# A change to a kernel

A Trainium2 kernel in Tile. Each change is traced through the code before it is run; then its result is given, and at the end why.

## The inputs

From the reference program:

~~~python
D_MODEL = 1024
BATCH = 1
SEQ = 2048
DEPTH = 2
CHUNK = 64
TM_HEAD = 64
TM_WIDTH = D_MODEL // 2
TM_HEADS = TM_WIDTH // TM_HEAD
TM_DECAY_RANK = 64
TM_AICL_RANK = 64
TM_LN_EPS = 64e-5
SC_WIDTH = D_MODEL // 2
SC_KERNEL = 3
CF_WIDTH = D_MODEL // 2
CF_KERNEL = 31
SSD_HEAD = 64
SSD_WIDTH = D_MODEL // 2
SSD_HEADS = SSD_WIDTH // SSD_HEAD
SSD_STATE = 128
SSD_GROUPS = 2
SSD_HPG = SSD_HEADS // SSD_GROUPS
SSD_CONV = 4
SSD_XBC = SSD_WIDTH + 2 * SSD_GROUPS * SSD_STATE
TM_COLS = 4 * TM_WIDTH + TM_DECAY_RANK + TM_AICL_RANK
SC_COLS = 4 * SC_WIDTH
EVEN_COLS = TM_COLS + SC_COLS
CF_COLS = 3 * CF_WIDTH
SSD_COLS = SSD_WIDTH + SSD_XBC + SSD_HEADS
ODD_COLS = CF_COLS + SSD_COLS
NORM_EPS = 1e-6
kernel_name = "hybrid_rwkv7_shortconv_conformer_ssd_trunk"
_first_inputs = setup_inputs
_narrow_inputs = setup_inputs
~~~

The reference program's inputs, by name, type and shape:

~~~text
x: float32 [1, 2048, 1024]
c: float32 [1, 1024]
ada_w: float32 [2, 1024, 3072]
ada_b: float32 [2, 3072]
norm_pre: float32 [2, 1024]
norm_post: float32 [2, 1024]
ev_w_in: float32 [1, 1024, 4224]
ev_w_out: float32 [1, 1024, 1024]
tm_mu: float32 [1, 2176]
tm_w0: float32 [1, 512]
tm_w2: float32 [1, 64, 512]
tm_a0: float32 [1, 512]
tm_a2: float32 [1, 64, 512]
tm_k_k: float32 [1, 8, 64]
tm_k_a: float32 [1, 8, 64]
tm_r_k: float32 [1, 8, 64]
tm_lnx_g: float32 [1, 512]
tm_lnx_b: float32 [1, 512]
sc_conv_w: float32 [1, 3, 512]
od_w_in: float32 [1, 1024, 3080]
od_w_out: float32 [1, 1024, 1024]
cf_conv_w: float32 [1, 31, 512]
cf_conv_b: float32 [1, 512]
cf_ln_g: float32 [1, 512]
cf_ln_b: float32 [1, 512]
ssd_conv_w: float32 [1, 4, 1024]
ssd_conv_b: float32 [1, 1024]
ssd_dt_bias: float32 [1, 8]
ssd_a_log: float32 [1, 8]
ssd_d: float32 [1, 8]
ssd_norm_g: float32 [1, 512]
~~~

## The kernel

This version passes the check below. Parts that the changes do not touch are left out, as marked.

~~~python
from contextlib import ExitStack
import numpy as np
import concourse.bass as bass
import concourse.tile as tile
from concourse import mybir
from concourse._compat import with_exitstack
F32 = mybir.dt.float32
F32R = mybir.dt.float32r
BF16 = mybir.dt.bfloat16
AF = mybir.ActivationFunctionType
ALU = mybir.AluOpType
AX = mybir.AxisListType
PSUM = bass.MemoryType.PSUM
DRAM = bass.MemoryType.DRAM
P = 128
D = 1024
KT = D // P
HALF = 1024
BL = 512
CH = 64
# ... lines 21 to 27 stand in the diff
_OFF = {}
_n = 0
for _name, _w in _COLS:
    _OFF[_name] = (_n, _n + _w)
    _n += _w
NCOL = _n
_CONST = [("ident", 128), ("maskbd", 128), ("onesbd", 128), ("tri", 128), ("parity", 2), ("xinit", 512)]
# ... lines 35 to 40 left out
def host_constants():
    c = np.zeros((P, NCONST + 512), np.float32)
    i = np.arange(P)
    c[:, slice(*_COFF["ident"])] = np.eye(P)
    s, t = i[:, None] % CH, np.arange(CH)[None, :]
    c[:, slice(*_COFF["maskbd"])] = np.concatenate([s < t, s <= t], 1)
    c[:, slice(*_COFF["onesbd"])] = i[:, None] // CH == i[None, :] // CH
    c[:, slice(*_COFF["tri"])] = i[:, None] <= i[None, :]
    dup = (i % 32) // 16
    c[:, slice(*_COFF["parity"])] = dup[:, None] == np.arange(2)[None, :]
    x = np.zeros((P, 16, 32), np.float32)
    for j in range(16):
        x[i, j, 2 * j + dup] = 1.0
    c[:, slice(*_COFF["xinit"])] = x.reshape(P, 512)
    return c
class Job:
    def __init__(self, load, evac, pre=None, mm=None):
        self.load, self.evac, self.pre, self.mm = load, evac, pre, mm
class Trunk:
# ... lines 60 to 66 stand in the diff
        self.act = pool("act", 2)
        self.wp = pool("wp", 4)
        self.xp = pool("xp", 4)
        self.small = pool("small", 3)
        self.pp = pool("pp", 3, space=PSUM)
        self.tr = pool("tr", 2, space=PSUM)
# ... lines 73 to 89 stand in the diff
    def cst(self, name):
        lo, hi = _COFF[name]
        return self.cc[:, lo:hi]
    def setup(self):
        nc, I = self.nc, self.I
        self.cp = self.const.tile([P, NCOL], F32, name="cp")
        nc.sync.dma_start(out=self.cp, in_=I["cols"])
# ... lines 97 to 103 stand in the diff
            n[0] += w
            return d[:, n[0] - w:n[0]]
        V = nc.vector
        self.omu = take(17)
        V.tensor_scalar(out=self.omu, in0=self.col("mu"), scalar1=-1.0, scalar2=1.0, op0=ALU.mult, op1=ALU.add)
        self.hw0, self.ha0 = take(4), take(4)
        V.tensor_scalar(out=self.hw0, in0=self.col("w0"), scalar1=0.5, scalar2=None, op0=ALU.mult)
        V.tensor_scalar(out=self.ha0, in0=self.col("a0"), scalar1=0.5, scalar2=None, op0=ALU.mult)
        self.hka, self.omhka = take(4), take(4)
        V.tensor_scalar(out=self.hka, in0=self.col("k_a"), scalar1=0.5, scalar2=None, op0=ALU.mult)
        V.tensor_scalar(out=self.omhka, in0=self.col("k_a"), scalar1=-0.5, scalar2=1.0, op0=ALU.mult, op1=ALU.add)
        self.nkk = take(4)
        V.tensor_scalar(out=self.nkk, in0=self.col("k_k"), scalar1=-1.0, scalar2=None, op0=ALU.mult)
        self.lnxg8 = take(4)
        V.tensor_scalar(out=self.lnxg8, in0=self.col("lnx_g"), scalar1=8.0, scalar2=None, op0=ALU.mult)
        self.hsdb = take(8)
        V.tensor_scalar(out=self.hsdb, in0=self.col("sd_b"), scalar1=0.5, scalar2=None, op0=ALU.mult)
        self.hcfg, self.hcflb = take(4), take(4)
        V.tensor_scalar(out=self.hcfg, in0=self.col("cf_g"), scalar1=0.5, scalar2=None, op0=ALU.mult)
        V.tensor_scalar(out=self.hcflb, in0=self.col("cf_lb"), scalar1=0.5, scalar2=None, op0=ALU.mult)
        self.carry = self.const.tile([P, 17 + 8], F32, name="carry")
        V.memset(self.carry, 0.0)
        self.ones = self.const.tile([P, P], F32, name="ones")
# ... lines 127 to 162 stand in the diff
        gp = self.const.tile([P, D], F32, name="gp")
        for hb in range(2):
            ps = self.tr.tile([P, BL], F32, name="tr")
# ... lines 166 to 172 stand in the diff
        return r
    def split(self, hi, lo, raw, eng=None):
        self.nc.scalar.copy(out=hi, in_=raw)
        (eng or self.nc.gpsimd).tensor_tensor(out=lo, in0=raw, in1=hi.bitcast(F32), op=ALU.subtract)
    def load_w(self, src, eng=None):
        r = self.raw(src)
        w = []
        for z in range(2):
            t = self.wp.tile([P, 2, BL], F32R, name="w")
            self.split(t[:, 0], t[:, 1], r[:, z * BL:(z + 1) * BL], eng)
            w.append(t)
        return lambda i, k: w[k // 4][:, i, (k % 4) * P:(k % 4 + 1) * P]
    def proj(self, ps, w, a):
        n = 0
        for k in range(KT):
            for i, j in ((0, 0), (0, 1), (1, 0)):
                self.nc.tensor.matmul(ps, lhsT=w(i, k), rhs=a[:, j, k * BL:(k + 1) * BL],
                                      start=(k == 0 and i + j == 0), stop=(k == KT - 1 and i == 1))
# ... lines 191 to 292 stand in the diff
        p = self.st
        self.SC = p.tile([P, 16, 2, P], F32, name="SC")
        self.AR = p.tile([P, 16, P], F32, name="AR")
        self.BKT = p.tile([P, 16, 2, CH], F32, name="BKT")
        self.UV = p.tile([P, 16, 2, CH], F32, name="UV")
        self.scal = p.tile([P, 16, 2], F32, name="scal")
# ... lines 299 to 309 left out
    def mixed(self, ps, ti, tag, bufs=1):
        nc = self.nc
        q = self.t.tile([P, BL + 1], F32, name="q", bufs=2)
        nc.scalar.activation(out=q[:, 1:BL + 1], in_=ps, func=AF.Copy, scale=self.col("mu", ti, ti + 1))
        nc.gpsimd.tensor_copy(q[:, 0:1], self.carry[:, ti:ti + 1])
        nc.gpsimd.tensor_copy(self.carry[:, ti:ti + 1], q[:, BL:BL + 1])
# ... lines 316 to 322 stand in the diff
        def evac_wda(bl, ps):
            self.wda[bl] = self.mixed(ps, 16, "wda", 2)
            A.activation(out=self.wda[bl][0:64], in_=self.wda[bl][0:64], func=AF.Tanh)
        jobs = [Job(W(16), evac_wda)]
# ... lines 327 to 333 stand in the diff
        t = self.t
        mult, add = ALU.mult, ALU.add
        R = (slice(0, 64), slice(64, 128))
        mask = self.cst("maskbd")
        pc = slice(p, p + 1)
        c3 = lambda ap: ap.rearrange("p (c t) -> p c t", t=CH)
        Pt, PI, E, kf, BK, bv, sg = ([None, None] for _ in range(7))
        cs = [slice(0, 8), slice(8, 16)]
        w2 = [None]
        def decay(bl):
            if bl == 0:
                w2[0] = t.tile([P, P], F32, name="w2a2")
                nc.sync.dma_start(out=w2[0], in_=self.I["w2a2"][:, p * P:(p + 1) * P])
            ps = self.tr.tile([P, BL], F32, name="tr")
            TE.matmul(ps, lhsT=w2[0][R[0]], rhs=self.wda[bl][R[0]], start=True, stop=True)
            lw = t.tile([P, BL], F32, name="tA")
            A.activation(out=lw, in_=ps, func=AF.Tanh, scale=0.5, bias=self.hw0[:, pc])
            V.tensor_scalar(out=lw, in0=lw, scalar1=-DECAY, scalar2=-DECAY, op0=mult, op1=add)
            V.tensor_tensor_scan(out=lw, data0=self.reset, data1=lw, initial=0.0, op0=mult, op1=add)
            ps = self.tr.tile([P, BL], F32, name="tr")
            TE.matmul(ps, lhsT=w2[0][R[1]], rhs=self.wda[bl][R[1]], start=True, stop=True)
            th = t.tile([P, BL], F32, name="tD", bufs=2)
            A.activation(out=th, in_=ps, func=AF.Tanh, scale=0.5, bias=self.ha0[:, pc])
            pt = t.tile([P, 8, CH + 1], F32, name="tP", bufs=2)
# ... lines 358 to 360 left out
            A.activation(out=pi, in_=lw, func=AF.Exp, scale=-1.0)
# ... lines 362 to 365 left out
        def evac_k(bl, ps):
            while self.chain_done < (bl + 1) * 8:
                self.tick()
# ... lines 369 to 373 left out
            bk = BK[bl] = t.tile([P, 8, P], F32, name="BK", bufs=2)
# ... lines 375 to 379 left out
            self.bg.append(norm(bl, kap))
        def norm(bl, kap):
            ps = self.tr.tile([P, 4, 2, CH], F32, name="tr")
            for q in range(4):
                TE.transpose(out=ps[:, q].rearrange("p r n -> p (r n)"), in_=kap[:, q * P:(q + 1) * P], identity=self.ident)
            yield
            sq = t.tile([P, 4, 2, CH], F32, name="tA")
            A.activation(out=sq, in_=ps, func=AF.Square)
            ss = self.small.tile([P, 4, 2], F32, name="kss")
            V.tensor_reduce(out=ss, in_=sq, axis=AX.X, op=add)
            V.tensor_scalar(out=ss, in0=ss, scalar1=1e-24, scalar2=None, op0=ALU.max)
            V.reciprocal(out=ss, in_=ss)
            for r in range(2):
                for par in range(2):
                    V.tensor_scalar(out=self.scal[R[1 - r], bl * 8 + par:bl * 8 + 8:2, r], in0=ss[R[par], :, r],
                                    scalar1=-0.5, scalar2=None, op0=mult)
            yield
        def evac_r(bl, ps):
            rm = self.mixed(ps, p, "tG", 2)
            V.tensor_tensor(out=self.AR[:, cs[bl], CH:P], in0=c3(rm), in1=Pt[bl][:, :, 1:CH + 1], op=mult)
            V.scalar_tensor_tensor(out=kf[bl], in0=rm, scalar=self.col("r_k", p, p + 1), in1=kf[bl], op0=mult, op1=mult)
            self.bg.append(scores(bl))
        def scores(bl):
            for c4 in range(2):
                pss = []
                for r in range(2):
                    ps = self.tr.tile([P, 4, P], F32, name="tr")
                    pss.append(ps)
                for c in range(4):
                    for r in range(2):
                        TE.matmul(pss[r][:, c], lhsT=BK[bl][R[r], c4 * 4 + c], rhs=self.AR[R[r], bl * 8 + c4 * 4 + c], start=True, stop=True)
# ... lines 411 to 417 left out
            pss = []
            for r in range(2):
                ps = self.tr.tile([P, 8, CH], F32, name="tr")
# ... lines 421 to 436 left out
            ps = self.tr.tile([P, BL], F32, name="tr")
# ... lines 438 to 441 left out
            ps = self.tr.tile([P, 4, 2, CH], F32, name="tr")
# ... lines 443 to 451 left out
            th = t.tile([P, BL], F32, name="tA")
# ... lines 453 to 457 left out
        for bl in range(2):
# ... lines 459 to 463 left out
    def inverse(self):
        nc = self.nc
        V, A, TE = nc.vector, nc.scalar, nc.tensor
# ... lines 467 to 469 left out
        mult, add = ALU.mult, ALU.add
        TT = t.tile([P, 32, 32], F32, name="BK", bufs=2)
        quad = [(1 - q // 2, q % 2, slice(q * 32, q * 32 + 32)) for q in range(4)]
        for hd, blk, rows in quad:
            src = SC[rows, :, hd, blk * 32:blk * 32 + 32].rearrange("p c t -> p t c").unsqueeze(2).broadcast_to([32, 32, 2, 16])
# ... lines 475 to 489 left out
        XF = t.tile([P, 32, 16, 2], F32, name="BK", bufs=2)
        V.tensor_tensor(out=XF, in0=X.rearrange("p j t -> p t j").unsqueeze(3).broadcast_to([P, 32, 16, 2]),
                        in1=self.cst("parity").unsqueeze(1).unsqueeze(1).broadcast_to([P, 32, 16, 2]), op=mult)
        XT = t.tile([P, 32, 2, 16], F32, name="BK", bufs=2)
        V.transpose(out=XT, in_=XF)
# ... lines 495 to 500 left out
        ps = self.tr.tile([P, 16, 32], F32, name="tr")
# ... lines 502 to 507 left out
        ps = self.tr.tile([P, 16, 32], F32, name="tr")
# ... lines 509 to 514 left out
    def wkv_chunk(self, p, c, yp):
        nc = self.nc
        V, A, G, TE = nc.vector, nc.scalar, nc.gpsimd, nc.tensor
        SC, AR, UV, BKT = self.SC, self.AR, self.UV, self.BKT
# ... lines 519 to 523 left out
        zp = self.ch.tile([P, CH], F32, name="ch")
# ... lines 525 to 530 left out
        up = self.ch.tile([P, CH], F32, name="ch")
# ... lines 532 to 537 left out
        sps = self.ch.tile([P, CH], F32, name="ch")
# ... lines 539 to 541 left out
        V.scalar_tensor_tensor(out=sn, in0=sps, scalar=PL, in1=sp, op0=ALU.mult, op1=ALU.add)
# ... lines 543 to 549 left out
    def wkv_out(self, h, p, bl, yp, bv, sg):
        nc = self.nc
        V, A, G, TE = nc.vector, nc.scalar, nc.gpsimd, nc.tensor
        add, mult = ALU.add, ALU.mult
# ... lines 554 to 556 left out
        m = self.small.tile([P, 8], F32, name="ym")
        V.tensor_reduce(out=m, in_=y, axis=AX.X, op=add)
        V.tensor_scalar(out=m, in0=m, scalar1=1.0 / CH, scalar2=None, op0=mult)
        V.tensor_tensor(out=y, in0=y, in1=m.unsqueeze(2).broadcast_to([P, 8, CH]), op=ALU.subtract)
        yield
        sq = self.t.tile([P, 8, CH], F32, name="tA")
        A.activation(out=sq, in_=y, func=AF.Square)
        v = self.small.tile([P, 8], F32, name="yv")
        V.tensor_reduce(out=v, in_=sq, axis=AX.X, op=add)
# ... lines 566 to 569 left out
        V.tensor_tensor(out=y, in0=y, in1=v.unsqueeze(2).broadcast_to([P, 8, CH]), op=mult)
        yield
        ps = self.tr.tile([P, BL], F32, name="tr")
        for q in range(4):
            TE.transpose(out=ps[:, q * P:(q + 1) * P], in_=y[:, 2 * q:2 * q + 2].rearrange("p a n -> p (a n)"), identity=self.ident)
        yield
        o = self.t.tile([P, BL], F32, name="yo", bufs=2)
        A.activation(out=o, in_=ps, func=AF.Identity, scale=self.lnxg8[:, p:p + 1], bias=self.col("lnx_b", p, p + 1))
        V.tensor_tensor(out=o, in0=o, in1=bv[bl], op=add)
        V.scalar_tensor_tensor(out=o, in0=o, scalar=0.5, in1=sg[bl], op0=mult, op1=mult)
# ... lines 580 to 583 left out
    def shortconv_jobs(self, h, g, W):
        nc = self.nc
        V, A, G = nc.vector, nc.scalar, nc.gpsimd
        add, mult = ALU.add, ALU.mult
        t = self.t
        hs, us = [None, None], [None, None]
        w = self.col("sc_w")
# ... lines 591 to 605 left out
        def evac_g(bl, ps):
            th = t.tile([P, BL], F32, name="tA")
            A.activation(out=th, in_=ps, func=AF.Tanh, scale=0.5)
# ... lines 609 to 612 left out
    def odd_setup(self):
        nc = self.nc
        V = nc.vector
        p = self.st
        mult = ALU.mult
        self.cfw = p.tile([P, 124], F32, name="cfw")
        V.tensor_scalar(out=self.cfw, in0=self.col("cf_w"), scalar1=0.5, scalar2=None, op0=mult)
        self.sdw = p.tile([P, 40], F32, name="sdw")
        V.tensor_scalar(out=self.sdw, in0=self.cp[:, _OFF["sd_w"][0]:_OFF["sd_b"][1]], scalar1=0.5, scalar2=None, op0=mult)
        self.na = p.tile([P, 8], F32, name="na")
        nc.scalar.activation(out=self.na, in_=self.col("a_log"), func=AF.Exp)
        V.tensor_scalar(out=self.na, in0=self.na, scalar1=-1.0, scalar2=None, op0=mult)
        self.ccf = p.tile([P, 4, 30], F32, name="ccf")
        V.memset(self.ccf, 0.0)
        self.csd = p.tile([P, 8, 3], F32, name="csd")
        V.memset(self.csd, 0.0)
# ... lines 629 to 635 stand in the diff
        jobs = [Job(self.load_dt, lambda bl, ps: self.evac_dt(b, st, ps), mm=self.mm_dt)]
        for g in range(2):
            jobs.append(Job(W(20 + g), lambda bl, ps, g=g: self.evac_xbc(4 + g, st, ps)))
        for g in range(2):
            jobs.append(Job(W(22 + g), lambda bl, ps, g=g: self.evac_xbc(6 + g, st, ps)))
        for j in range(4):
            jobs.append(Job(W(16 + j), lambda bl, ps, j=j: self.evac_xbc(j, st, ps)))
        for j in range(4):
            jobs.append(Job(W(12 + j), lambda bl, ps, j=j: self.evac_gate(st["sz"], j, ps, "sz")))
        cf = []
        for j in range(4):
            cf.append(Job(W(4 + j), lambda bl, ps, j=j: self.evac_glu(st, j, ps)))
            cf.append(Job(W(j), lambda bl, ps, j=j: self.evac_val(st, j, ps)))
        cg = [Job(W(8 + j), lambda bl, ps, j=j: self.evac_gate(st["cg"], j, ps, "cg")) for j in range(4)]
        def last(bl, ps, f=jobs[-1].evac):
            f(bl, ps)
            for q in range(4):
                self.bg.append(self.ssd_chunk(b, q, st))
        jobs[-1].evac = last
        def last(bl, ps, f=cg[-1].evac):
            f(bl, ps)
            self.bg.append(self.conf_out(b, st))
        cg[-1].evac = last
        return jobs + cf + cg
    def evac_gate(self, out, j, ps, tag):
        out[j] = th = self.t.tile([P, BL], F32, name=tag, bufs=4)
        self.nc.scalar.activation(out=th, in_=ps, func=AF.Tanh, scale=0.5)
        self.nc.vector.scalar_tensor_tensor(out=th, in0=th, scalar=1.0, in1=ps, op0=ALU.add, op1=ALU.mult)
    def evac_glu(self, st, g, ps):
        st["th"] = self.t.tile([P, BL], F32, name="tA")
        self.nc.scalar.activation(out=st["th"], in_=ps, func=AF.Tanh, scale=0.5)
    def evac_val(self, st, g, ps):
        nc = self.nc
        V, G = nc.vector, nc.gpsimd
        u = self.t.tile([P, BL + 30], F32, name="u", bufs=2)
        G.tensor_copy(u[:, 0:30], self.ccf[:, g])
        V.scalar_tensor_tensor(out=u[:, 30:BL + 30], in0=st["th"], scalar=1.0, in1=ps, op0=ALU.add, op1=ALU.mult)
        G.tensor_copy(self.ccf[:, g], u[:, BL:BL + 30])
        self.bg.append(self.conv31(st, g, u))
    def conv31(self, st, g, u):
        nc = self.nc
        V, A, G = nc.vector, nc.scalar, nc.gpsimd
        add, mult = ALU.add, ALU.mult
        w = lambda j: self.cfw[:, 4 * j + g:4 * j + g + 1]
        acc = st["co"][g] = self.t.tile([P, BL], F32, name="co", bufs=4)
        side = self.t.tile([P, BL], F32, name="cs")
        A.activation(out=acc, in_=u[:, 0:BL], func=AF.Identity, scale=w(0), bias=self.col("cf_b", g, g + 1))
        A.mul(out=side, in_=u[:, 1:BL + 1], mul=w(1))
        pool = list(range(2, 2 + POOL_TAPS))
        dve = list(range(2 + POOL_TAPS, 31))
        while dve:
# ... lines 687 to 689 left out
            if pool:
                j = pool.pop(0)
                pr = self.t.tile([P, BL], F32, name="pr", bufs=2)
                A.mul(out=pr, in_=u[:, j:j + BL], mul=w(j))
                G.tensor_tensor(out=side, in0=pr, in1=side, op=add)
            yield
        assert not pool
        V.tensor_tensor(out=acc, in0=acc, in1=side, op=add)
        yield
    def conf_out(self, b, st):
        nc = self.nc
        V, A, G, TE = nc.vector, nc.scalar, nc.gpsimd, nc.tensor
        add, mult = ALU.add, ALU.mult
# ... lines 703 to 705 left out
        for q in range(4):
            ps = self.tr.tile([P, BL], F32, name="tr")
            for g in range(4):
                TE.transpose(out=ps[:, g * P:(g + 1) * P], in_=co[g][:, q * P:(q + 1) * P], identity=self.ident)
            yield
            sts = self.small.tile([P, 6], F32, name="bst")
# ... lines 712 to 722 left out
            ps = self.tr.tile([P, BL], F32, name="tr")
# ... lines 724 to 726 left out
            w = t.tile([P, BL], F32, name="yo", bufs=2)
# ... lines 728 to 738 left out
        V, A, G = nc.vector, nc.scalar, nc.gpsimd
        add, mult = ALU.add, ALU.mult
# ... lines 741 to 752 left out
        V.scalar_tensor_tensor(out=acc, in0=th, scalar=1.0, in1=acc, op0=add, op1=mult)
# ... lines 754 to 760 left out
        ps = self.tr.tile([P, 4, P], F32, name="tr")
# ... lines 762 to 782 left out
    def evac_dt(self, b, st, ps):
        raw = self.t.tile([16, BL], F32, name="tA")
        self.nc.scalar.copy(out=raw, in_=ps[0:16])
        self.bg.insert(0, self.ssd_dt(b, st, raw))
    def ssd_dt(self, b, st, raw):
        nc = self.nc
        V, A, G, TE = nc.vector, nc.scalar, nc.gpsimd, nc.tensor
        add, mult = ALU.add, ALU.mult
        t = self.t
        ps = self.tr.tile([P, 4, 16], F32, name="tr")
# ... lines 793 to 799 left out
        V.tensor_tensor(out=z, in0=r[:, :, 0:8], in1=r[:, :, 8:16], op=add)
        V.tensor_tensor(out=z, in0=z, in1=self.col("dt_b").unsqueeze(1).broadcast_to([P, 4, 8]), op=add)
        V.scalar_tensor_tensor(out=u, in0=z, scalar=-1.0, in1=z, op0=mult, op1=ALU.max)
        A.activation(out=u, in_=u, func=AF.Exp, scale=-1.0)
        yield
        V.tensor_scalar(out=s, in0=u, scalar1=2.0, scalar2=None, op0=add)
        V.reciprocal(out=s, in_=s)
        V.tensor_tensor(out=u, in0=u, in1=s, op=mult)
        V.tensor_tensor(out=s, in0=u, in1=u, op=mult)
        V.tensor_scalar(out=h, in0=s, scalar1=1.0 / 17, scalar2=None, op0=mult)
# ... lines 810 to 812 left out
        V.scalar_tensor_tensor(out=h, in0=h, scalar=1.0, in1=u, op0=add, op1=mult)
        V.tensor_scalar(out=z, in0=z, scalar1=0.0, scalar2=None, op0=ALU.max)
        V.scalar_tensor_tensor(out=dt, in0=h, scalar=2.0, in1=z, op0=mult, op1=add)
        V.tensor_tensor(out=da, in0=dt, in1=self.na.unsqueeze(1).broadcast_to([P, 4, 8]), op=mult)
        yield
        ps = self.tr.tile([P, 4, 8], F32, name="tr")
        TE.matmul(ps, lhsT=self.cst("tri"), rhs=da, start=True, stop=True)
# ... lines 820 to 822 left out
        ps = self.tr.tile([32, P], F32, name="tr")
        TE.transpose(out=ps, in_=acs.rearrange("p c h -> p (c h)"), identity=self.ident)
        at = t.tile([32, P], F32, name="at")
# ... lines 826 to 832 left out
    def ssd_chunk(self, b, q, st):
        nc = self.nc
        V, A, G, TE = nc.vector, nc.scalar, nc.gpsimd, nc.tensor
        add, mult, sub = ALU.add, ALU.mult, ALU.subtract
        t = self.t
        dt, acs, el, ad, B, C, sz = (st[n] for n in ("dt", "acs", "el", "ad", "B", "C", "sz"))
# ... lines 839 to 843 left out
        nc.sync.dma_start(out=rep, in_=ad[q * 8:(q + 1) * 8].unsqueeze(0).broadcast_to([P, 8, P]))
        ps = self.tr.tile([P, 4, P], F32, name="tr")
        for g in range(2):
            TE.matmul(ps[:, g], lhsT=B[g][:, ts], rhs=C[g][:, ts], start=True, stop=True)
            TE.transpose(out=ps[:, 2 + g], in_=B[g][:, ts], identity=self.ident)
        yield
        cb = t.tile([P, 2, P], F32, name="cb")
        V.tensor_tensor(out=cb, in0=ps[:, 0:2], in1=self.cst("tri").unsqueeze(1).broadcast_to([P, 2, P]), op=mult)
        BT = t.tile([P, 2, P], F32, name="BT")
        A.copy(out=BT, in_=ps[:, 2:4])
        cd = self.small.tile([P, 8], F32, name="cd")
        A.activation(out=cd, in_=rep[:, :, P - 1], func=AF.Exp)
        de = self.small.tile([P, 8], F32, name="de")
        V.tensor_tensor(out=de, in0=rep[:, :, P - 1], in1=acs[:, q], op=sub)
        A.activation(out=de, in_=de, func=AF.Exp)
        xd = t.tile([P, BL], F32, name="xd")
        V.tensor_tensor(out=h3(xd), in0=x, in1=hb(dt[:, q]), op=mult)
        yield
        xw = t.tile([P, BL], F32, name="xw")
        V.tensor_tensor(out=h3(xw), in0=h3(xd), in1=hb(de), op=mult)
# ... lines 864 to 868 left out
        for g in range(2):
            V.tensor_tensor(out=rep[:, 4 * g:4 * g + 4], in0=rep[:, 4 * g:4 * g + 4],
                            in1=cb[:, g:g + 1].broadcast_to([P, 4, P]), op=mult)
        yield
        sps = self.ch.tile([P, BL], F32, name="ch")
        for g in range(2):
            TE.matmul(sps[:, g * 256:(g + 1) * 256], lhsT=BT[:, g], rhs=xw[:, g * 256:(g + 1) * 256], start=True, stop=True)
        yo = self.yps.tile([P, BL], F32, name="yp")
        for g in range(2):
            TE.matmul(yo[:, g * 256:(g + 1) * 256], lhsT=C[g][:, ts], rhs=self.S[:, g * 256:(g + 1) * 256], start=True, stop=True)
# ... lines 879 to 883 left out
        V.tensor_tensor(out=h3(sn), in0=h3(self.S), in1=hb(cd), op=mult)
        V.tensor_tensor(out=sn, in0=sn, in1=sps, op=add)
        self.S = sn
        y = t.tile([P, BL], F32, name="sy")
        V.tensor_tensor(out=h3(y), in0=h3(yo), in1=hb(el[:, q]), op=mult)
        yield
        V.tensor_tensor(out=h3(xw), in0=x, in1=hb(self.col("sd_d")), op=mult)
        V.tensor_tensor(out=y, in0=y, in1=xw, op=add)
        V.tensor_tensor(out=y, in0=y, in1=yd, op=add)
        ps = self.tr.tile([P, BL], F32, name="tr")
        for j in range(4):
            TE.transpose(out=ps[:, j * P:(j + 1) * P], in_=sz[j][:, ts], identity=self.ident)
        yield
        V.tensor_tensor(out=y, in0=y, in1=ps, op=mult)
        sq = t.tile([P, BL], F32, name="th", bufs=2)
        ss = self.small.tile([P, 1], F32, name="ss")
        A.activation(out=sq, in_=y, func=AF.Square, accum_out=ss)
        self.rstd(ss, SSDW, 4e-6)
        yield
        yield
        V.tensor_scalar(out=y, in0=y, scalar1=ss, scalar2=None, op0=mult)
        yield
        ps = self.tr.tile([P, 4, P], F32, name="tr")
        for j in range(4):
            TE.transpose(out=ps[:, j], in_=y[:, j * P:(j + 1) * P], identity=self.ident)
        yield
        o = t.tile([P, 4, P], F32, name="yo", bufs=2)
        V.tensor_tensor(out=o, in0=ps, in1=self.col("sd_ng").unsqueeze(2).broadcast_to([P, 4, P]), op=mult)
        nc.sync.dma_start(out=self.y[1][b][:, 4:8, ts], in_=o)
        yield
SSDW = 512
POOL_TAPS = 9
def tile_trunk(ctx, tc, I, out, T):
# ... lines 917 to 964 stand in the diff
        "sd_b": col(a["ssd_conv_b"]), "sd_ng": col(a["ssd_norm_g"]), "dt_b": rep(a["ssd_dt_bias"]), "a_log": rep(a["ssd_a_log"]),
        "sd_d": rep(a["ssd_d"]),
    }
    f["cols"] = np.concatenate([parts[n] for n, _ in _COLS], 1)
    f["consts"] = host_constants()
    return {n: np.ascontiguousarray(v, dtype=np.float32) if v.dtype == np.float32 else v for n, v in f.items()}
def kernel(**inputs):
    import concourse.bacc as bacc
    from concourse.bass_utils import run_bass_kernel_spmd
    T = inputs["x"].shape[1]
    nc = bacc.Bacc("TRN2", target_bir_lowering=False, num_devices=1)
    arrays, I = {}, {}
    for n, v in lay_out(inputs).items():
        arrays[f"in_{n}_dram"] = v
        I[n] = nc.dram_tensor(f"in_{n}_dram", v.shape, mybir.dt.from_np(v.dtype), kind="ExternalInput").ap()
    out = nc.dram_tensor("out_0_dram", (T, D), F32, kind="ExternalOutput").ap()
    with tile.TileContext(nc) as tc, ExitStack() as ctx:
        tile_trunk(ctx, tc, I, out, T)
    r = run_bass_kernel_spmd(nc, [arrays], core_ids=[0])
    return r.results[0]["out_0_dram"].reshape(1, T, D)
~~~

## The check

Each version is built for the chip and then run in the instruction-level simulator with its race detector on. The run must end, and the outputs must be finite and agree with the reference within bounds. A version can fail by a data race, a semaphore race, a deadlock, NaN or inf, wrong values, a read of memory that it has not written, or a refusal by the build. The simulator fills memory that was never written with NaN and refuses most reads of bytes that still belong to an earlier tile. Tile gives a tile its slot at its first write; tiles of one tag take their slots in the order in which the code first writes them, while other ready work may be reordered; a deadlock over slots is found when the kernel is built.

## Change 1, to the kernel above

~~~diff
--- before.py
+++ after.py
@@ -21,7 +21,7 @@
 TM_TILES = 17
 DECAY = 0.5 * float(np.exp(-0.5))
 _COLS = [
-    ("ada_b", 48), ("norm_pre", 16), ("norm_post", 16), ("mu", 17), ("w0", 4), ("a0", 4), ("k_k", 4),
+    ("c", 8), ("ada_b", 48), ("norm_pre", 16), ("norm_post", 16), ("mu", 17), ("w0", 4), ("a0", 4), ("k_k", 4),
     ("k_a", 4), ("r_k", 4), ("lnx_g", 4), ("lnx_b", 4), ("sc_w", 12), ("cf_w", 124), ("cf_b", 4),
     ("cf_g", 4), ("cf_lb", 4), ("sd_w", 32), ("sd_b", 8), ("sd_ng", 4), ("dt_b", 8), ("a_log", 8), ("sd_d", 8),
 ]
@@ -60,7 +60,8 @@
     def __init__(self, ctx, tc, I, out, T, dbg=None):
         self.ctx, self.tc, self.nc, self.I, self.out, self.T = ctx, tc, tc.nc, I, out, T
         self.NH = T // HALF
-        self.bg = []
+        self.bg, self.urgent, self.slow = [], [], []
+        self.h, self.wo = {}, {}
         nc = self.nc
         pool = lambda n, b, **k: ctx.enter_context(tc.tile_pool(name=n, bufs=b, **k))
         self.const = pool("const", 1)
@@ -73,17 +74,23 @@
         self.ch = pool("ch", 1, space=PSUM)
         self.yps = pool("yps", 2, space=PSUM)
         self.dram = pool("dram", 1, space=DRAM)
-    def tick(self, n=1):
-        for _ in range(n):
-            if not self.bg:
-                return
+    def step(self, queue):
+        if queue:
             try:
-                next(self.bg[0])
+                next(queue[0])
             except StopIteration:
-                self.bg.pop(0)
-    def drain(self, gen=None):
-        while self.bg and (gen is None or gen in self.bg):
-            self.tick()
+                queue.pop(0)
+    def tick(self):
+        self.step(self.bg)
+        self.step(self.urgent or self.slow)
+    def drain(self, *queues):
+        for queue in queues:
+            while queue:
+                self.step(queue)
+    def ready(self, made, key):
+        while key not in made:
+            self.step(self.urgent or self.slow)
+        return made[key]
     def col(self, name, a=0, b=None):
         lo, hi = _OFF[name]
         return self.cp[:, lo + a:(hi if b is None else lo + b)]
@@ -97,7 +104,7 @@
         self.cc = self.const.tile([P, NCONST], F32, name="cc")
         nc.scalar.dma_start(out=self.cc, in_=I["consts"][:, :NCONST])
         self.ident = self.cst("ident")
-        d = self.const.tile([P, 80], F32, name="derived")
+        d = self.const.tile([P, 88], F32, name="derived")
         self.derived = d
         n = [0]
         def take(w):
@@ -127,36 +134,41 @@
         V.memset(self.ones, 1.0)
         self.nhalf = self.const.tile([P, 8], F32, name="nhalf")
         V.memset(self.nhalf, -0.5)
-        self.ada, self.gp = {}, {}
+        self.gp = {}
+        self.cact = take(8)
+        nc.scalar.activation(out=self.cact, in_=self.col("c"), func=AF.Tanh, scale=0.5)
+        V.scalar_tensor_tensor(out=self.cact, in0=self.cact, scalar=1.0, in1=self.col("c"), op0=ALU.add, op1=ALU.mult)
+        V.tensor_scalar(out=self.cact, in0=self.cact, scalar1=0.5, scalar2=None, op0=ALU.mult)
+        self.mod = [self.const.tile([P, 24], F32, name=f"mod{l}") for l in range(2)]
+        self.gs = [self.const.tile([P, 16], F32, name=f"gs{l}") for l in range(2)]
         self.yready = [0, 0]
         NBLK = self.T // BL
         self.y = [[self.dram.tile([P, KT, BL], F32, name=f"y{l}_{b}") for b in range(NBLK)] for l in range(2)]
         self.x1 = [self.dram.tile([P, D], F32, name=f"x1_{t}") for t in range(self.T // P)]
-    def modulation(self, l):
-        nc, I = self.nc, self.I
+    def mod_tile(self, l, j, r):
+        nc = self.nc
+        ps = self.ch.tile([P, 1], F32, name="ch")
+        for k in range(KT):
+            nc.tensor.matmul(ps, lhsT=r[:, k * P:(k + 1) * P], rhs=self.cact[:, k:k + 1], start=k == 0, stop=k == KT - 1)
+        m = self.mod[l][:, j:j + 1]
+        nc.vector.tensor_tensor(out=m, in0=ps, in1=self.col("ada_b", 24 * l + j, 24 * l + j + 1), op=ALU.add)
+        if 8 <= j < 16:
+            nc.vector.scalar_tensor_tensor(out=self.gs[l][:, j - 8:j - 7], in0=m, scalar=1.0,
+                                           in1=self.col("norm_pre", 8 * l + j - 8, 8 * l + j - 7), op0=ALU.add, op1=ALU.mult)
+        if j >= 16:
+            nc.vector.tensor_tensor(out=self.gs[l][:, j - 8:j - 7], in0=m, in1=self.col("norm_post", 8 * l + j - 16, 8 * l + j - 15),
+                                    op=ALU.mult)
+    def modulation(self, l, tiles, spread):
+        for j in tiles:
+            r = self.raw(self.I["ada_w"][l, j])
+            for _ in range(spread):
+                yield
+            self.mod_tile(l, j, r)
+            yield
+    def gate_row(self, l):
+        nc = self.nc
         V = nc.vector
-        crow = self.xp.tile([P, D], F32, name="x")
-        nc.sync.dma_start(out=crow, in_=I["c"][0:1, :].broadcast_to([P, D]))
-        cact = self.xp.tile([P, D], F32, name="x")
-        nc.scalar.activation(out=cact, in_=crow, func=AF.Tanh, scale=0.5)
-        V.scalar_tensor_tensor(out=cact, in0=cact, scalar=1.0, in1=crow, op0=ALU.add, op1=ALU.mult)
-        mod = self.const.tile([P, 24], F32, name=f"mod{l}")
-        for j in range(24):
-            at = self.xp.tile([P, D], F32, name="x") if l or j % 2 else self.t.tile([P, D], F32, name="BK", bufs=2)
-            nc.sync.dma_start(out=at, in_=I["ada_w"][l, j])
-            V.scalar_tensor_tensor(out=at, in0=at, scalar=0.5, in1=cact, op0=ALU.mult, op1=ALU.mult, accum_out=mod[:, j:j + 1])
-            yield
-        V.tensor_tensor(out=mod, in0=mod, in1=self.col("ada_b", 24 * l, 24 * l + 24), op=ALU.add)
-        shift = mod[:, 0:8]
-        gs = self.const.tile([P, 16], F32, name=f"gs{l}")
-        V.scalar_tensor_tensor(out=gs[:, 0:8], in0=mod[:, 8:16], scalar=1.0, in1=self.col("norm_pre", 8 * l, 8 * l + 8),
-                               op0=ALU.add, op1=ALU.mult)
-        V.tensor_tensor(out=gs[:, 8:16], in0=mod[:, 16:24], in1=self.col("norm_post", 8 * l, 8 * l + 8), op=ALU.mult)
-        self.ada[l] = (gs, shift)
-    def gate_row(self, l):
-        nc = self.nc
-        V = nc.vector
-        gs = self.ada[l][0]
+        gs = self.gs[l]
         dg = self.xp.tile([P, 8, P], F32, name="x")
         V.tensor_tensor(out=dg, in0=self.ident.unsqueeze(1).broadcast_to([P, 8, P]),
                         in1=gs[:, 8:16].unsqueeze(2).broadcast_to([P, 8, P]), op=ALU.mult)
@@ -166,7 +178,8 @@
             for q in range(4):
                 nc.tensor.matmul(ps[:, q * P:(q + 1) * P], lhsT=self.ones, rhs=dg[:, hb * 4 + q], start=True, stop=True)
             V.tensor_copy(gp[:, hb * BL:(hb + 1) * BL], ps)
-        return gp
+            yield
+        self.gp[l] = gp
     def raw(self, src):
         r = self.xp.tile([P, D], F32, name="x")
         self.nc.sync.dma_start(out=r if len(src.shape) == 2 else r.rearrange("p (k t) -> p k t", k=src.shape[1]), in_=src)
@@ -191,102 +204,156 @@
                 n += 1
                 if n % 4 == 0:
                     self.tick()
-    def run_jobs(self, jobs, acts):
-        nxt = jobs[0].load()
-        for n, job in enumerate(jobs):
-            w, nxt = nxt, None
-            for bl, a in enumerate(acts):
-                if job.pre:
-                    job.pre(bl)
-                ps = self.pp.tile([P, BL], F32, name="pp")
-                if bl == 0 and n + 1 < len(jobs):
-                    nxt = jobs[n + 1].load()
-                (job.mm or self.proj)(ps, w, a)
-                job.evac(bl, ps)
-    def hblock(self, l, b):
-        nc = self.nc
-        gs, shift = self.ada[l]
+    def run_jobs(self, jobs, acts, freed):
+        N, B = len(jobs), len(acts)
+        if B == 1:
+            order = [(n, 0) for n in range(N)]
+        else:
+            order = [(n, bl) for m in range(2, N - 2) for n, bl in ((m, 0), (m, 1))]
+            pair = lambda n: [(n, 0), (n + 1, 0), (n, 1), (n + 1, 1)]
+            order = pair(0) + order + pair(N - 2)
+        w, todo, uses, left = {}, list(range(N)), [B] * N, [N] * B
+        for n, bl in order:
+            job = jobs[n]
+            if n not in w:
+                w[n] = jobs[todo.pop(0)].load()
+            a = self.ready(self.h, acts[bl])
+            if job.pre:
+                job.pre(bl)
+            ps = self.pp.tile([P, BL], F32, name="pp")
+            if todo and len(w) < 2:
+                w[todo[0]] = jobs[todo.pop(0)].load()
+            (job.mm or self.proj)(ps, w[n], a)
+            uses[n] -= 1
+            if not uses[n]:
+                del w[n]
+            left[bl] -= 1
+            if not left[bl]:
+                freed(bl)
+            job.evac(bl, ps)
+    def norm_rows(self, x):
+        nc = self.nc
+        ss = self.small.tile([P, 1], F32, name="ss")
+        ss2 = self.small.tile([P, 2], F32, name="ss2")
+        sq = self.t.tile([P, BL], F32, name="tA")
+        for z in range(2):
+            nc.scalar.activation(out=sq, in_=x[:, z * BL:(z + 1) * BL], func=AF.Square, accum_out=ss2[:, z:z + 1])
+        nc.vector.tensor_tensor(out=ss, in0=ss2[:, 0:1], in1=ss2[:, 1:2], op=ALU.add)
+        self.rstd(ss, D, 1e-6)
+        nc.vector.tensor_scalar(out=x, in0=x, scalar1=ss, scalar2=None, op0=ALU.mult)
+    def to_columns(self, l, a, xs, d0, nd, off):
+        nc = self.nc
+        n = len(xs) * P
+        ps = self.tr.tile([P, BL], F32, name="tr")
+        for dd in range(nd):
+            for q, x in enumerate(xs):
+                nc.tensor.transpose(out=ps[:, dd * n + q * P:dd * n + (q + 1) * P], in_=x[:, (d0 + dd) * P:(d0 + dd + 1) * P],
+                                    identity=self.ident)
+        for dd in range(nd):
+            d = d0 + dd
+            tmp = self.t.tile([P, n], F32, name="yo", bufs=2)
+            nc.scalar.activation(out=tmp, in_=ps[:, dd * n:(dd + 1) * n], func=AF.Identity,
+                                 scale=self.gs[l][:, d:d + 1], bias=self.mod[l][:, d:d + 1])
+            o = slice(d * BL + off, d * BL + off + n)
+            nc.vector.tensor_copy(a[:, 0, o], tmp)
+            nc.vector.tensor_tensor(out=a[:, 1, o], in0=tmp, in1=a.bitcast(F32)[:, 0, o], op=ALU.subtract)
+    def x_rows(self, l, t, x):
+        self.nc.sync.dma_start(out=x, in_=self.I["x"][t * P:(t + 1) * P] if l == 0 else self.x1[t])
+        return x
+    def hblock(self, l, b, spread=1):
+        a = None
+        for half in range(2):
+            xs = [self.x_rows(l, b * 4 + half * 2 + q, self.xp.tile([P, D], F32, name="x")) for q in range(2)]
+            yield
+            for x in xs:
+                self.norm_rows(x)
+            for _ in range(spread):
+                yield
+            if a is None:
+                a = self.act.tile([P, 2, KT * BL], F32R, name="act")
+            for g in range(4):
+                self.to_columns(l, a, xs, 2 * g, 2, half * 256)
+                for _ in range(spread):
+                    yield
+        self.h[l, b] = a
+    def first_block(self):
+        xs = [self.x_rows(0, t, self.t.tile([P, D], F32, name="x0", bufs=4)) for t in range(4)]
+        r = {}
+        for d in range(KT):
+            for j in (8 + d, d):
+                r[j] = self.t.tile([P, D], F32, name="ada", bufs=16)
+                self.nc.sync.dma_start(out=r[j], in_=self.I["ada_w"][0, j])
+        for x in xs:
+            self.norm_rows(x)
         a = self.act.tile([P, 2, KT * BL], F32R, name="act")
-        for half in range(2):
-            xs = []
-            for q in range(2):
-                t = b * 4 + half * 2 + q
-                x = self.xp.tile([P, D], F32, name="x")
-                nc.sync.dma_start(out=x, in_=self.I["x"][t * P:(t + 1) * P] if l == 0 else self.x1[t])
-                ss = self.small.tile([P, 1], F32, name="ss")
-                sq = self.t.tile([P, BL], F32, name="tA")
-                ss2 = self.small.tile([P, 2], F32, name="ss2")
-                for z in range(2):
-                    nc.scalar.activation(out=sq, in_=x[:, z * BL:(z + 1) * BL], func=AF.Square, accum_out=ss2[:, z:z + 1])
-                nc.vector.tensor_tensor(out=ss, in0=ss2[:, 0:1], in1=ss2[:, 1:2], op=ALU.add)
-                self.rstd(ss, D, 1e-6)
-                nc.vector.tensor_scalar(out=x, in0=x, scalar1=ss, scalar2=None, op0=ALU.mult)
-                xs.append(x)
-            for g in range(4):
-                ps = self.tr.tile([P, BL], F32, name="tr")
-                for dd in range(2):
-                    for q in range(2):
-                        nc.tensor.transpose(out=ps[:, dd * 256 + q * P:dd * 256 + (q + 1) * P],
-                                            in_=xs[q][:, (2 * g + dd) * P:(2 * g + dd + 1) * P], identity=self.ident)
-                for dd in range(2):
-                    d = 2 * g + dd
-                    tmp = self.t.tile([P, 256], F32, name="yo", bufs=2)
-                    nc.scalar.activation(out=tmp, in_=ps[:, dd * 256:(dd + 1) * 256], func=AF.Identity,
-                                         scale=gs[:, d:d + 1], bias=shift[:, d:d + 1])
-                    o = d * BL + half * 256
-                    nc.vector.tensor_copy(a[:, 0, o:o + 256], tmp)
-                    nc.vector.tensor_tensor(out=a[:, 1, o:o + 256], in0=tmp, in1=a.bitcast(F32)[:, 0, o:o + 256], op=ALU.subtract)
-        return a
+        for d in range(KT):
+            for j in (8 + d, d):
+                self.mod_tile(0, j, r[j])
+            self.to_columns(0, a, xs, d, 1, 0)
+        self.h[0, 0] = a
     def rstd(self, ss, n, eps):
         nc = self.nc
         nc.gpsimd.tensor_scalar(out=ss, in0=ss, scalar1=1.0 / n, scalar2=eps, op0=ALU.mult, op1=ALU.add)
         nc.gpsimd.tensor_tensor(out=ss, in0=ss, in1=self.nhalf[:, 0:1], op=ALU.pow)
-    def out_proj(self, l, tiles):
-        nc, I = self.nc, self.I
+    def w_out(self, l, dh, spread=0):
+        w = self.act.tile([P, 2, KT * BL], F32R, name="act")
+        for k in range(0, KT, 2):
+            s = slice(k * BL, (k + 2) * BL)
+            r = self.raw(self.I["w_out"][l, dh][:, s])
+            for _ in range(spread):
+                yield
+            self.split(w[:, 0, s], w[:, 1, s], r, self.nc.vector)
+            self.wo[l, dh] = w
+            for kk in (k, k + 1):
+                self.wo[l, dh, kk] = w
+            yield
+    def out_proj(self, l, order, freed):
+        nc = self.nc
         V = nc.vector
-        if l not in self.gp:
-            self.gp[l] = self.gate_row(l)
-        gp = self.gp[l]
-        ws = []
-        for dh in range(2):
-            w = self.act.tile([P, 2, KT * BL], F32R, name="act")
-            for k in range(0, KT, 2):
-                s = slice(k * BL, (k + 2) * BL)
-                self.split(w[:, 0, s], w[:, 1, s], self.raw(I["w_out"][l, dh][:, s]), V)
-            ws.append(w)
-        tiles = list(tiles)
-        def load(t):
+        gp = self.ready(self.gp, l)
+        tiles = list(range(self.T // P))
+        y, pss, uses = {}, {}, [0, 0]
+        def load():
+            t = tiles.pop(0)
             while self.yready[l] <= t:
                 self.tick()
             b, o = t // 4, (t % 4) * P
-            return self.load_w(self.y[l][b][:, :, o:o + P])
-        nxt = load(tiles[0])
-        for t in tiles:
-            y = nxt
-            x = self.xp.tile([P, D], F32, name="x")
-            nc.sync.dma_start(out=x, in_=I["x"][t * P:(t + 1) * P] if l == 0 else self.x1[t])
-            pss = []
-            ss2 = self.small.tile([P, 2], F32, name="ss2")
-            for dh in range(2):
-                if dh == 1 and t != tiles[-1]:
-                    nxt = load(t + 1)
-                ps = self.pp.tile([P, BL], F32, name="pp")
-                for k in range(KT):
-                    for i, j in ((0, 0), (0, 1), (1, 0)):
-                        nc.tensor.matmul(ps, lhsT=y(i, k), rhs=ws[dh][:, j, k * BL:(k + 1) * BL],
-                                         start=(k == 0 and i + j == 0), stop=(k == KT - 1 and i == 1))
-                    if k % 2:
-                        self.tick()
-                sq = self.t.tile([P, BL], F32, name="tA")
-                nc.scalar.activation(out=sq, in_=ps, func=AF.Square, accum_out=ss2[:, dh:dh + 1])
-                pss.append(ps)
+            y[t] = self.load_w(self.y[l][b][:, :, o:o + P])
+        load()
+        for t, dh in order:
+            if t not in y:
+                load()
+            ps = self.pp.tile([P, BL], F32, name="pp")
+            if tiles and len(y) < 2:
+                load()
+            for k in range(KT):
+                w = self.ready(self.wo, (l, dh, k))
+                for i, j in ((0, 0), (0, 1), (1, 0)):
+                    nc.tensor.matmul(ps, lhsT=y[t](i, k), rhs=w[:, j, k * BL:(k + 1) * BL],
+                                     start=(k == 0 and i + j == 0), stop=(k == KT - 1 and i == 1))
+                if k % 2:
+                    self.tick()
+            uses[dh] += 1
+            if uses[dh] == self.T // P:
+                freed(dh)
+            if dh == 0:
+                ss2 = self.small.tile([P, 2], F32, name="ss2")
+                pss[t] = [ss2]
+            pss[t].append(ps)
+            sq = self.t.tile([P, BL], F32, name="tA")
+            nc.scalar.activation(out=sq, in_=ps, func=AF.Square, accum_out=pss[t][0][:, dh:dh + 1])
+            if dh == 0:
+                continue
+            del y[t]
+            ss2, *ps = pss.pop(t)
+            x = self.x_rows(l, t, self.xp.tile([P, D], F32, name="x"))
             ss = self.small.tile([P, 1], F32, name="ss")
             V.tensor_tensor(out=ss, in0=ss2[:, 0:1], in1=ss2[:, 1:2], op=ALU.add)
             self.rstd(ss, D, 1e-6)
-            for dh in range(2):
+            for z in range(2):
                 o = self.t.tile([P, BL], F32, name="yo", bufs=2)
-                V.scalar_tensor_tensor(out=o, in0=pss[dh], scalar=ss, in1=gp[:, dh * BL:(dh + 1) * BL], op0=ALU.mult, op1=ALU.mult)
-                nc.gpsimd.tensor_tensor(out=x[:, dh * BL:(dh + 1) * BL], in0=x[:, dh * BL:(dh + 1) * BL], in1=o, op=ALU.add)
+                V.scalar_tensor_tensor(out=o, in0=ps[z], scalar=ss, in1=gp[:, z * BL:(z + 1) * BL], op0=ALU.mult, op1=ALU.mult)
+                nc.gpsimd.tensor_tensor(out=x[:, z * BL:(z + 1) * BL], in0=x[:, z * BL:(z + 1) * BL], in1=o, op=ALU.add)
             nc.sync.dma_start(out=self.x1[t] if l == 0 else self.out[t * P:(t + 1) * P], in_=x)
     def even_setup(self):
         nc = self.nc
@@ -316,7 +383,7 @@
         o = self.t.tile([P, BL], F32, name=tag, bufs=bufs)
         nc.vector.scalar_tensor_tensor(out=o, in0=ps, scalar=self.omu[:, ti:ti + 1], in1=q[:, 0:BL], op0=ALU.mult, op1=ALU.add)
         return o
-    def even(self, h, acts):
+    def even(self, h, acts, freed):
         A = self.nc.scalar
         W = lambda ti: (lambda: self.load_w(self.I["w_in0"][ti]))
         self.wda = [None, None]
@@ -327,7 +394,7 @@
         for g in range(4):
             jobs += self.rwkv_jobs(h, g, W)
             jobs += self.shortconv_jobs(h, g, W)
-        self.run_jobs(jobs, acts)
+        self.run_jobs(jobs, acts, freed)
     def rwkv_jobs(self, h, p, W):
         nc = self.nc
         V, A, G, TE = nc.vector, nc.scalar, nc.gpsimd, nc.tensor
@@ -629,7 +696,7 @@
         s = p.tile([P, BL], F32, name="S", bufs=2)
         V.memset(s, 0.0)
         self.S = s
-    def odd(self, b, a):
+    def odd(self, b):
         W = lambda ti: (lambda: self.load_w(self.I["w_in1"][ti]))
         st = {"B": [None] * 2, "C": [None] * 2, "sz": [None] * 4, "co": [None] * 4, "cg": [None] * 4}
         st["xT"] = self.t.tile([P, 4, BL], F32, name="xT")
@@ -917,48 +984,59 @@
     k = Trunk(ctx, tc, I, out, T)
     k.setup()
     NH = T // HALF
+    NB = T // BL
+    with ExitStack() as e:
+        k.t = e.enter_context(tc.tile_pool(name="start", bufs=1))
+        k.first_block()
     with ExitStack() as e:
         k.st = e.enter_context(tc.tile_pool(name="st0", bufs=1))
         k.t = e.enter_context(tc.tile_pool(name="t0", bufs=1))
         k.even_setup()
-        for _ in k.modulation(0):
-            pass
+        k.urgent.append(k.hblock(0, 1))
+        k.slow += [k.modulation(0, range(16, 24), 6), k.gate_row(0), k.modulation(1, range(24), 6)]
         for h in range(NH):
-            acts = [k.hblock(0, 2 * h), k.hblock(0, 2 * h + 1)]
-            k.even(h, acts)
-        k.out_proj(0, range(T // P))
-        for _ in k.modulation(1):
-            pass
-        k.drain()
+            k.even(h, [(0, 2 * h), (0, 2 * h + 1)],
+                   lambda bl: k.urgent.append(k.hblock(0, 2 * h + 2 + bl) if h + 1 < NH else k.w_out(0, bl)))
+        k.drain(k.slow)
+        n = T // P
+        k.out_proj(0, [(t, dh) for t in range(n - 2) for dh in range(2)] + [(t, dh) for dh in range(2) for t in (n - 2, n - 1)],
+                   lambda dh: (k.slow if dh else k.urgent).append(k.hblock(1, dh, 8 * dh or 1)))
+        k.drain(k.urgent, k.bg)
     with ExitStack() as e:
         k.st = e.enter_context(tc.tile_pool(name="st1", bufs=1))
         k.t = e.enter_context(tc.tile_pool(name="t1", bufs=1))
         k.odd_setup()
-        for b in range(T // BL):
-            a = k.hblock(1, b)
-            k.run_jobs(k.odd(b, a), [a])
-        k.out_proj(1, range(T // P))
-        k.drain()
+        k.slow.append(k.gate_row(1))
+        for b in range(NB):
+            def freed(bl):
+                if b + 2 < NB:
+                    k.slow.append(k.hblock(1, b + 2, 8))
+                elif b + 2 == NB:
+                    k.slow.append(k.w_out(1, 0, 8))
+                else:
+                    k.urgent.append(k.w_out(1, 1))
+            k.run_jobs(k.odd(b), [(1, b)], freed)
+        k.out_proj(1, [(t, dh) for t in range(n) for dh in range(2)], lambda dh: None)
+        k.drain(k.bg)
     return k
 def lay_out(inputs):
     a = {n: np.asarray(v) for n, v in inputs.items()}
     f = {}
     f["x"] = np.ascontiguousarray(a["x"][0])
-    f["c"] = a["c"]
-    f["ada_w"] = np.ascontiguousarray(a["ada_w"].transpose(0, 2, 1)).reshape(2, 24, P, D)
-    w = a["ev_w_in"][0]
-    f["w_in0"] = np.ascontiguousarray(w.reshape(KT, P, w.shape[1] // P, P).transpose(2, 1, 0, 3)).reshape(-1, P, D)
+    tiles = lambda w: np.ascontiguousarray(w.reshape(KT, P, w.shape[1] // P, P).transpose(2, 1, 0, 3)).reshape(-1, P, D)
+    f["ada_w"] = np.stack([tiles(w) for w in a["ada_w"]])
+    f["w_in0"] = tiles(a["ev_w_in"][0])
     w = a["od_w_in"][0]
     pad = np.zeros((D, 112), np.float32)
     w = np.concatenate([w, w[:, -8:], pad], 1)
-    f["w_in1"] = np.ascontiguousarray(w.reshape(KT, P, w.shape[1] // P, P).transpose(2, 1, 0, 3)).reshape(-1, P, D)
+    f["w_in1"] = tiles(w)
     w = np.stack([a["ev_w_out"][0], a["od_w_out"][0]])
     f["w_out"] = np.ascontiguousarray(w.reshape(2, KT, P, 2, BL).transpose(0, 3, 2, 1, 4)).reshape(2, 2, P, KT * BL)
     f["w2a2"] = np.concatenate([a["tm_w2"][0], a["tm_a2"][0]], 0)
     col = lambda v: np.ascontiguousarray(np.asarray(v).reshape(-1, P).T)
     rep = lambda v: np.ascontiguousarray(np.broadcast_to(np.asarray(v).reshape(1, -1), (P, np.asarray(v).size)))
     parts = {
-        "ada_b": col(a["ada_b"]), "norm_pre": col(a["norm_pre"]), "norm_post": col(a["norm_post"]), "mu": col(a["tm_mu"]),
+        "c": col(a["c"]), "ada_b": col(a["ada_b"]), "norm_pre": col(a["norm_pre"]), "norm_post": col(a["norm_post"]), "mu": col(a["tm_mu"]),
         "w0": col(a["tm_w0"]), "a0": col(a["tm_a0"]), "k_k": col(a["tm_k_k"]), "k_a": col(a["tm_k_a"]), "r_k": col(a["tm_r_k"]),
         "lnx_g": col(a["tm_lnx_g"]), "lnx_b": col(a["tm_lnx_b"]), "sc_w": col(a["sc_conv_w"]), "cf_w": col(a["cf_conv_w"]),
         "cf_b": col(a["cf_conv_b"]), "cf_g": col(a["cf_ln_g"]), "cf_lb": col(a["cf_ln_b"]), "sd_w": col(a["ssd_conv_w"]),
~~~

### Trace

1. The hunks in the diff's order.
 - `_COLS` gains `("c", 8)`, and `derived` grows from 80 to 88 columns.
 - `__init__`, `step`, `tick`, `drain` and `ready` introduce three queues and the dicts `h` and `wo`.
 - `setup` makes `cact`, `mod` and `gs`.
 - Modulation moves to the PE with tag `ch` (1 slot), and `gate_row` becomes a generator using `xp`, `tr` and `gp`.
 - `run_jobs` gets a new visiting order and a weight dict `w` over tags `xp` (4), `wp` (4) and `pp` (3).
 - `norm_rows`, `to_columns`, `hblock` and `first_block` use `tA`, `tr`, `yo`, `act` (2), `x0` (4) and `ada` (16).
 - `w_out` and `out_proj` use `act`, `xp`, `wp`, `pp`.
 - `tile_trunk` queues the generators, and `lay_out` re-lays `ada_w` and packs `c`.

2. Columns. The printed takes sum to 17+8+8+4+4+8+8 = 57, and `take(8)` makes 65, within 88. `cact` column k is c[kP+p], written by the Tanh and two vector operations before any matmul. `sd_w` and `sd_b` stay adjacent, so the `sdw` slice holds. Closed.

3. Modulation. `tiles(w)` turns [1024, 3072] into [24, P, KT*P], so `r[:, k * P:(k + 1) * P]` is a [K, M] stationary block and the product is one column [P, 1]. `gs` receives columns 0..7 for j = 8..15 and 8..15 for j = 16..23. Each column that `to_columns` reads for layer 0 is written by `mod_tile` just before it in `first_block`. Layer 1 is complete because `k.drain(k.slow)` precedes `out_proj(0)`. The bias is read from PSUM by VectorE with only one PSUM tensor input, which the Trainium skill's PSUM page allows. Closed.

4. Can a `ch` tile from `mod_tile` wedge the wkv chain? It is written and read inside one step. A `zp` has a reader that needs no `mod_tile` result, so the slot comes free. No cycle is visible.

5. Space of `start`: x0 16 KiB, ada 64, tA 2, yo 4, together 86; act 64, wp 16, xp 16; the visible constants are roughly 10. About 192 KiB against the roughly 208 usable that the Trainium skill's SBUF page gives. The gap is far above 5 KiB. Closed.

6. `act` slots. The blocks (0,0) and (0,1) take both. `freed(bl)` is called after the last matmul of a block is coded, so each later block or `w_out` takes the slot of a block whose readers are already in the code. In layer 1, blocks 2 and 3 hand over to `w_out(1,0)` and `w_out(1,1)`. `ready` never spins on empty queues: for every key but (0,0), which `first_block` has already made, a generator has been queued before. Closed.

7. `out_proj(0)` tail: (14,0), (15,0), (14,1), (15,1). Three `pp` tiles are alive at (14,1), and tile 14 is evacuated before (15,1) is written. Four `wp` tiles hold two `y`s. `ss2` has two alive plus a transient one, within 3. Closed.

8. `run_jobs`, order. For the even layer B = 2. `pair(0)` gives (0,0), (1,0), (0,1), (1,1); then (2,0), (2,1), ...; `pair(N - 2)` ends. So w[0] must live through (1,0) to (0,1). The intended set is jobs 0 and 1, that is 2 × 2 = 4 `wp` tiles, exactly the pool. Is the set really that?

9. The prefetch line is `w[todo[0]] = jobs[todo.pop(0)].load()`. Python evaluates the right-hand side first and the target's subscript afterwards. The pop therefore happens before `todo[0]` is read, and the key is one too high.
 - (0,0): 0 is not in `w`, so `w[n] = jobs[todo.pop(0)].load()` loads job 0 into w[0]; todo = [1, 2, ...]. The prefetch pops 1, loads job 1, and stores it in w[2]. todo = [2, 3, ...].
 - (1,0): 1 is not in `w`, so job 2 is popped and loaded into w[1]. `w` now has keys 0, 2 and 1: three jobs.

10. Slots at that moment. Each `load_w` makes two tiles of tag `w` in a pool of 4. Job 0's two are needed until (0,1); job 1's two sit in w[2] and are read at (2,0). Job 2's two are tiles five and six. Their first write, `self.split(t[:, 0], t[:, 1], ...)`, needs a slot released by job 0's weights or by job 1's.

11. Could the wait resolve through reordering? Job 0's weights are released by the matmuls of (0,1), and these do not use w[1]. But they write a tile of tag `pp`, and `ps = self.pp.tile([P, BL], F32, name="pp")` for (1,0) comes before it in the code. Tiles of one tag are first written in code order, so (0,1)'s `pp` tile waits for the first matmul of (1,0). That matmul reads `w(0, 0)`, job 2's first tile, which waits for a `wp` slot. The other release, job 1's weights at (2,1), also writes a later `pp` tile. The cycle is: job 2's weights, then (1,0)'s `pp` first write, then (0,1)'s `pp` first write, then job 0's release, then job 2's weights. With three `pp` slots, space in `pp` does not help: the order alone blocks it.

12. Could Python stop earlier, with `todo[0]` on an empty list? Four rwkv and four shortconv jobs per group give 33 jobs, by the 33 column tiles of `EVEN_COLS`; the return lines are left out. From (2,0) on, an even n pops n+1 under key n+2, and an odd n pops n+1 into w[n]. At n = 30 job 31 is popped and todo = [32], so the key 32 exists. (31,0) then pops 32, and at (32,0) todo is empty and the line is skipped. For the odd layer N = 1+2+2+4+4+8+4 = 25; n = 22 pops 23 and leaves [24], and n = 23 pops 24. No IndexError, so the code is traced to its end.

13. Effect beyond the slots: job 1's matmuls use job 2's weights and the reverse, pairwise through both layers. In layer 1 job 1 also runs with job 2's weights. If the build did go through, the values would be finite and wrong.

14. Remaining places. In layer 1, `st["th"]` (tag `tA`) is held over a projection while `hblock` may run `norm_rows`. With spread 8 the norms fall at about steps 2 and 43 of the slow queue, before the conformer jobs at about tick 75, and the reader of `th` does not need that block. No cycle shown.

15. Weighing. The mis-keyed prefetch yields two faults: a slot cycle on `w` and `pp` in the first two jobs of the even layer, which holds on every schedule, and swapped weights. The cycle is met first, since it is found when the kernel is built and no output is computed. The forecast is a deadlock, with wrong values as the next possibility should the builder find a way around the `pp` order.

Verdict before the run: it deadlocks (chance of passing: 3 in 100).

### Result

The version deadlocked.

~~~text
DeadlockException: Deadlock detected!
Tile tP_2062 (needed by I-2063, InstMemset from kernel.py::425) is waiting for a slot of tag 'tP' (without tag= or offset=, a tile's tag is its name) of pool 't0' (bufs=2); all of that tag's slots are held by tP_624, tP_806.
Tile w_606 (needed by I-607, InstTensorCopy from kernel.py::188) is waiting for a slot of tag 'w' (without tag= or offset=, a tile's tag is its name) of pool 'wp' (bufs=4); all of that tag's slots are held by w_483, w_486, w_492, w_495.
Tile w2a2_2050 (needed by I-2051, InstDMACopy from kernel.py::413) is waiting for a slot of tag 'w2a2' (without tag= or offset=, a tile's tag is its name) of pool 't0' (bufs=1); all of that tag's slots are held by w2a2_612.
Tile x_1276 (needed by I-1277, InstDMACopy from kernel.py::185) is waiting for a slot of tag 'x' (without tag= or offset=, a tile's tag is its name) of pool 'xp' (bufs=4); all of that tag's slots are held by x_1019, x_1192, x_604, x_869.
If the tiles on a line above must be live at the same time, raise bufs= for their tag or give some of them another tag.
  line 1059, in kernel: with tile.TileContext(nc) as tc, ExitStack() as ctx:
~~~

## Trying a fix

Steps 9 and 10 found it. `w_606`, needed at I-607, is the fifth tile of tag `w`; `w_483`, `w_486`, `w_492` and `w_495` are the two pairs before it and fill `bufs=4`. The prefetch must store each load under the index that it popped.

~~~diff
--- before.py
+++ after.py
@@ -223,5 +223,6 @@
             ps = self.pp.tile([P, BL], F32, name="pp")
             if todo and len(w) < 2:
-                w[todo[0]] = jobs[todo.pop(0)].load()
+                m = todo.pop(0)
+                w[m] = jobs[m].load()
             (job.mm or self.proj)(ps, w[n], a)
             uses[n] -= 1
~~~

Job 1 now sits under key 1, so (1,0) loads nothing and `w` never holds more than two jobs, four `wp` tiles. Job 2 is fetched at (1,1), after (0,1) has released job 0. The same line swapped the weights in both layers, and that goes too. The risk is a fault hidden so far: the shared `ch` slot beside the wkv chain, `tA` held over a projection, or a space total. The printed counts show none, so passing is likelier than not. Chance of passing: 75 in 100.

The patched version passed the check.

The run confirms that storing each load under the popped index cures the fault: at most two jobs' weights are live, so the slot cycle is gone. The passed check covers the swapped weights too, since wrong values would have failed it. No order is added, and the early load and the change's visiting order stay. It does not show that every schedule is free of the `ch` and `tA` doubts, and the patched version was not run on a chip.

## Why change 1 failed

Two rules decide the case. Python evaluates the right side of an assignment before the subscript of its target, so a pop there shifts the key. Tiles of one tag are first written in code order, as the statement of the check says; that closes the cycle through `pp`. Before the change, `nxt` held the prefetched weights without any key, and each job was loaded once and used in list order.

On a chip. The build stops while the instructions are being ordered, so no program exists and nothing reaches a chip.

The trace in hindsight. The forecast was right. Step 9 decided it, with steps 10 and 11.

One sentence of step 3 is false: the bias is not read from PSUM. In `mod_tile`, `in0=ps` is the PSUM input and the bias `self.col("ada_b", ...)` lies in SBUF, in `cp`; one PSUM tensor input remains, so the step's conclusion stands. The recount agrees: 57 and 65 columns, 86 KiB for `start`, 33 and 25 jobs, no IndexError.

Step 12 rested on left-out return lines, which `EVEN_COLS` supports. Step 11 rested on the `pp` link, which the message does not print, so that link stays likely.

Step 13's swapped weights were never run by themselves, since the failing build computed no output; the patch removes them together with the slot cycle. The doubts of steps 4 and 14 about `ch` and `tA` were left open by the failing build. The patched version leaves those lines as they were and passes, so neither doubt became a fault in the check.

To carry over. When a change replaces a single prefetch variable by a dict filled in one assignment that both pops and indexes a list, evaluate the right side first, then list the live keys per trip and count their tiles against the pool's slots.
